# Two-layer trunk: dilated attention, gated recurrence, FFNs and adaptive normalisation

A Trainium2 kernel in raw Bass, and a series of changes to it. Each change is traced through the code, then its result is given.

The kernel runs an attention layer and a gated recurrent layer over 256 tokens, each followed by a feed-forward block. The sync queue streams 126 weight units into three `raw` slots; the scalar and vector engines split each unit into a high and a low part, and the PE multiplies them. Beside this, the gpsimd queue loads `ada_w`, the vector engine accumulates 96 `ada_op` steps into two `acc` buffers, and the PE reduces each finished block with `reduce_task` into a PSUM bank that `ada_evac` or `ada_row` empties. Explicit semaphores order the engines: `split` frees a `raw` slot, `ada_used` counts accumulations, `ada_red` counts reductions and `ada_ev` counts evacuations.

## The inputs

The reference program's inputs, by name, type and shape:

~~~text
x: float32 [1, 256, 1024]
c: float32 [1, 1024]
rel_bias: float32 [32, 24]
ada_w: float32 [2, 1024, 6144]
ada_b: float32 [2, 6144]
norm_mix: float32 [2, 1024]
norm_ffn: float32 [2, 1024]
attn_w_qkv: float32 [1, 1024, 9216]
attn_w_out: float32 [1, 1024, 1024]
attn_q_gain: float32 [1, 3, 128]
attn_k_gain: float32 [1, 3, 128]
hgrn_w_in: float32 [1, 1024, 4096]
hgrn_w_out: float32 [1, 1024, 1024]
hgrn_gnorm: float32 [1, 128]
hgrn_lower_bounds: float32 [2, 1024]
ffn_w1: float32 [2, 1024, 2816]
ffn_w3: float32 [2, 1024, 2816]
ffn_w2: float32 [2, 2816, 1024]
~~~

## The kernel

This version passes the check below. Parts that the changes do not touch are left out, as marked.

~~~python
from contextlib import ExitStack
import numpy as np
import concourse.bass as bass
from concourse import mybir
ALU = mybir.AluOpType
ACT = mybir.ActivationFunctionType
AX_X = mybir.AxisListType.X
F32 = mybir.dt.float32
F32R = mybir.dt.float32r
I32 = mybir.dt.int32
P = 128
SEQ = 256
D = 1024
KC = D // P
T = SEQ // P
HEADS = 8
GROUPS = ((128, 1), (512, 4), (2048, 16))
NG = len(GROUPS)
BUCKETS = 32
MAX_DISTANCE = 2048
F = ((8 * D // 3 + 255) // 256) * 256
FC = 256
NF = F // FC
EPS = 1e-6
MASKED = -1e30
UNIT = 2048
RAW = 3
SPL = 3
AHEAD = 2
PAIRS = HEADS // 2
QU = 9
ADA_COLS = D
FIRST = 8
ADA_RING = 2
ADA_BLOCKS = 6 * D // ADA_COLS
ADA_LATE = 2 * KC + PAIRS * QU + 4
LEVELS = 8
PRODUCTS = LEVELS + 2
M_OUT0 = PAIRS * QU
M_FFN0 = M_OUT0 + 4
M_IN = M_FFN0 + 3 * NF
M_OUT1 = M_IN + 16
M_FFN1 = M_OUT1 + 4
UNITS = M_FFN1 + 3 * NF
def distance_table():
    table = np.zeros((NG * BUCKETS + NG, 2 * P + P - 1), np.float32)
    exact = BUCKETS // 2
    for g, (window, dil) in enumerate(GROUPS):
        for i in range(table.shape[1]):
            dist = 2 * P - 1 - i
            if dist < 0 or dist > window or dist % dil:
                table[NG * BUCKETS + g, i] = 1.0
                continue
            large = exact + int(np.log(max(dist, 1) / exact) / np.log(MAX_DISTANCE / exact) * (BUCKETS - exact))
            table[g * BUCKETS + (dist if dist < exact else min(large, BUCKETS - 1)), i] = 1.0
    return table
def mask_rows():
    rows = np.zeros((NG, NG * HEADS), np.float32)
    for g in range(NG):
        rows[g, g * HEADS:(g + 1) * HEADS] = MASKED
    return rows
# ... lines 62 to 69 left out
def gh(level):
    return 1 << (level - 1)
def hybrid_trunk(nc, a, out):
    TABLE = 2 * P + P - 1
    GH = NG * HEADS
    with ExitStack() as ctx:
        def sb(name, shape, dt=F32):
            return ctx.enter_context(nc.sbuf_tensor(name, shape, dt))
        def sem(name):
            return ctx.enter_context(nc.semaphore(name))
        bank = [ctx.enter_context(nc.psum_tensor(f"bank{i}", [P, 512], F32)) for i in range(8)]
# ... lines 81 to 138 left out
        def hidT(v, n):
            return v[:, 2 * (n % 2):2 * (n % 2) + 2, :]
        scratch = nc.dram_tensor("bias_rows", (GH, TABLE), F32, kind="Internal").ap()
# ... lines 142 to 145 left out
        names = """x_in rows_in masks_in rel_in tab_out out_done
            rounded split pe_unit
            pool_setup pool_chain
            cols_t cols_s cact_s lbd_s lb_s
            ada_used ada_half ada_red ada_ev adab_in0 adab_in1 ada_zero
            tab_mm tab_cp
            xn_ssq xn_ln xn_rstd xn_s xn_tr xn_aff xn_aff_s xn_hi xn_lo res
# ... lines 153 to 160 left out
        def cols_of(w, c0, n, k0, nk):
            return w.rearrange("(k p) n -> p k n", p=P)[:, k0:k0 + nk, c0:c0 + n]
        def pieces(m):
            if m < M_OUT0:
                pr, j = divmod(m, QU)
                w = a["attn_w_qkv"][0]
                col = lambda g, which: (3 * g + which) * D + pr * 256
                if j == 8:
                    return [(cols_of(w, col(2, 2), 256, 0, 8), 8, 0, 256)]
                k0 = 4 * (j % 2)
                left, right = ((j // 2, 0), (j // 2, 1)) if j < 6 else ((0, 2), (1, 2))
                return [(cols_of(w, col(*left), 256, k0, 4), 4, 0, 256), (cols_of(w, col(*right), 256, k0, 4), 4, 256, 256)]
            if M_IN <= m < M_OUT1:
                c, j = divmod(m - M_IN, 2)
                first = [1024, 0, 2048, 1536, 512, 2560, 3072, 3584][c]
                return [(cols_of(a["hgrn_w_in"][0], first, 512, 4 * j, 4), 4, 0, 512)]
            for base, w in ((M_OUT0, a["attn_w_out"][0]), (M_OUT1, a["hgrn_w_out"][0])):
                if base <= m < base + 4:
                    return [(cols_of(w, 0, 1024, 2 * (m - base), 2), 2, 0, 1024)]
            layer, r = (0, m - M_FFN0) if m < M_IN else (1, m - M_FFN1)
            kind, j = ffn_step(r)
            if kind == 2:
                return [(cols_of(a["ffn_w2"][layer], 0, 1024, 2 * j, 2), 2, 0, 1024)]
            return [(cols_of(a["ffn_w1"][layer], j * FC, FC, 4 * kind, 4), 4, 0, FC),
                    (cols_of(a["ffn_w3"][layer], j * FC, FC, 4 * kind, 4), 4, FC, FC)]
        def ffn_step(r):
            if r < 2:
                return r, 0
            if r == 3 * NF - 1:
                return 2, NF - 1
            j, k = divmod(r + 1, 3)
            return (k, j) if k < 2 else (2, j - 1)
        def hidden_after(r):
            kind, j = ffn_step(r)
            return 0 if r == 2 else j + 1 if kind == 2 and j < NF - 1 else None
        need, came = [], [0] * RAW
        for m in range(UNITS):
            came[m % RAW] += 16 * len(pieces(m))
            need.append(came[m % RAW])
        def load_bias(sp, h):
            if h >= 2:
                sp.wait_ge(s["att_nm"], 2 * (h - 1))
            skewed = bass.AP(scratch.tensor, h * TABLE, [[1, P], [HEADS * TABLE, NG], [1, SEQ]])
            sp.dma_start(bias[:, h % 2], skewed).then_inc(bias_in[h % 2], 16)
        @block.sync
        def _(sp):
            sp.dma_start(x[:], a["x"][0].rearrange("(t p) d -> p t d", p=P)).then_inc(s["x_in"], 16)
            for n, (name, r0, nr) in enumerate(ROWS):
                src = a[name].rearrange(ROW_AP[name], d=P)
                sp.dma_start(rows[r0:r0 + nr, :], src).then_inc(s["rows_in"], 16)
            for g in range(NG):
                sp.wait_ge(s["pool_setup"], 4)
                sp.dma_start(rel3[g * BUCKETS:(g + 1) * BUCKETS, g * HEADS:(g + 1) * HEADS],
                             a["rel_bias"][:, g * HEADS:(g + 1) * HEADS]).then_inc(s["rel_in"], 16)
            sp.dma_start(rel3[NG * BUCKETS:, :], a["mask_rows"]).then_inc(s["rel_in"], 16)
            sp.dma_start(tabw, a["distance_table"]).then_inc(s["rel_in"], 16)
            for m in range(UNITS):
                if m == 0:
                    sp.wait_ge(s["ada_used"], KC + 1)
                if m >= RAW:
                    sp.wait_ge(s["split"], m - RAW + 1)
                for src, nk, c0, n in pieces(m):
                    slot = raw[:, m % RAW, :].rearrange("p (k n) -> p k n", k=nk)
                    sp.dma_start(slot[:, :, c0:c0 + n], src).then_inc(raw_in[m % RAW], 16)
                if m == 2:
                    sp.dma_start(masks[:], a["pair_masks"]).then_inc(s["masks_in"], 16)
                    sp.wait_ge(s["tab_cp"], 1)
                    sp.dma_start(scratch, tabT).then_inc(s["tab_out"], 16)
                    sp.wait_ge(s["tab_out"], 16)
                    load_bias(sp, 0)
                    load_bias(sp, 1)
                for h in range(2, HEADS):
                    if m == QU * (h // 2 + 1) + 4 * (h % 2):
                        load_bias(sp, h)
            for t in range(T):
                sp.wait_ge(s["res"], 4 * 3 + 2 * (t + 1))
                sp.dma_start(out[0, t * P:(t + 1) * P, :], x[:, t]).then_inc(s["out_done"], 16)
            sp.wait_ge(s["out_done"], 16 * T)
        @block.gpsimd
        def _(pool):
            pool.memset(ident[:], 0.0).then_inc(s["pool_setup"], 1)
            pool.memset(ones[:], 1.0).then_inc(s["pool_setup"], 1)
            pool.memset(eps[:], EPS).then_inc(s["pool_setup"], 1)
            pool.memset(rel3, 0.0).then_inc(s["pool_setup"], 1)
            pool.wait_ge(s["pool_setup"], 1)
            pool.affine_select(out=ident[:], in_=ident[:], compare_op=ALU.not_equal, fill=1.0, base=0,
                               pattern=[[-1, P]], channel_multiplier=1).then_inc(s["pool_setup"], 1)
            for n in range(2 * ADA_BLOCKS * KC):
                layer, b, k = n // (ADA_BLOCKS * KC), n // KC % ADA_BLOCKS, n % KC
                if k == 0:
                    blk = ADA_BLOCKS * layer + b
                    if blk >= 2:
                        pool.wait_ge(s["ada_red"], tasks_until(blk - 2))
                        pool.memset(acc[:, blk % 2], 0.0).then_inc(s["ada_zero"], 1)
                    pool.wait_ge(s["ada_zero"], max(1, blk))
                    pool.dma_start(acc[0:1, blk % 2, :], a["ada_b"][layer:layer + 1, b * ADA_COLS:(b + 1) * ADA_COLS]
                                   ).then_inc(s[f"adab_in{blk % 2}"], 16)
                if n < 2 * KC:
                    if n >= FIRST:
                        pool.wait_ge(s["ada_used"], n - FIRST + 1)
                    pool.dma_start(first_w[n % FIRST], a["ada_w"][layer, k * P:(k + 1) * P, b * ADA_COLS:(b + 1) * ADA_COLS]
                                   ).then_inc(first_in[n % FIRST], 16)
                    continue
                if n >= 2 * KC + ADA_RING:
                    pool.wait_ge(s["ada_used"], n - ADA_RING + 1)
                pool.dma_start(ada_w[:, n % ADA_RING], a["ada_w"][layer, k * P:(k + 1) * P, b * ADA_COLS:(b + 1) * ADA_COLS]
                               ).then_inc(ada_in[n % ADA_RING], 16)
            def rec_diff(half, level):
                E, G = rE[:, level % 2], rG[half]
# ... lines 270 to 287 left out
        PURE = PAIRS * QU
        def chunk_end(n):
            pr, c = divmod(n, 5)
            return pr * QU + (2 * c + 2 if c < 4 else 9)
        def blocks_of(qt):
            return [(g, kt) for g in range(NG) for kt in range(qt + 1)]
        LATE = 4 * (PAIRS - 1)
        def second(J):
            return J > LATE and J % 2 == 1
        def before(J):
            return J - 1 if J > LATE else J
        def probs(J):
            return (part(9216, [384]), part(9600, [384])) if second(J) else (prob, probT)
        def stat(J, i):
            c = (48 if second(J) else 24) + i
            return small[:, c:c + 1]
        def score_bank(J):
            return bank[6] if second(J) else bank[4]
        def out_bank(J):
            return bank[6][:, 384:512] if second(J) else bank[7][:, 0:P]
        @block.tensor
        def _(pe):
# ... lines 310 to 327 left out
            def norm_t(q, t):
                pe.wait_ge(s["xn_s"], 2 * q + t + 1)
                if q and t:
                    pe.wait_ge(s["ada_ev"], pv[1])
                for g in range(2):
                    for k in range(4):
# ... lines 334 to 336 left out
            def first_units(q, m, dst):
                for t in range(T):
                    for j in range(2):
# ... lines 340 to 342 left out
                        unit(m + j, hT_hi, hT_lo, 4, 4 * j, 512, dst, j == 0, j == 1, tiles=(t,))
            pv = [0, 0]
            def reduce_task(r, b=7):
                blk, kind, half = TASKS[r]
                pe.wait_ge(s["ada_used"], KC * (blk + 1))
                if r:
                    pe.wait_ge(s["ada_ev"], r)
                if pv[0]:
                    pe.wait_ge(s["ot_ev"], pv[0])
                pv[1] = r + 1
                src = acc[:, blk % 2, :]
                if kind == "row":
# ... lines 355 to 365 left out
            for t in range(T):
                norm_t(0, t)
            pe.wait_ge(s["ada_used"], KC)
            for r in range(2):
                reduce_task(r, 3)
            pe.wait_ge(s["tab_cp"], 1)
            def qkv_unit(m):
                pr, j = divmod(m, QU)
                n = 5 * pr + min(j // 2, 4)
                if j % 2 == 0 and n >= 2:
                    c = (n - 2) % 5
# ... lines 377 to 415 left out
            def att_values(J):
# ... lines 417 to 419 left out
                if J:
                    pe.wait_ge(s["ot_ev"], before(J))
                pe.wait_ge(s["ada_ev"], pv[1])
                pv[0] = J + 1
                todo = blocks_of(qt)
                for i, (g, kt) in enumerate(todo):
# ... lines 426 to 429 left out
            def qkv_extra(m):
                pr, j = divmod(m, QU)
                if pr >= 1:
                    J = 4 * (pr - 1) + j // 2
# ... lines 434 to 448 left out
            Y = [[bank[0], bank[1]], [bank[2], bank[3]]]
            def out_tile(v, t):
                unit(M_OUT0 + v, oT_hi, oT_lo, 2, 2 * v, 512, Y, v == 0, False, tiles=(t,))
# ... lines 452 to 476 left out
            def ffn(f, base):
                q = 2 * f + 1
                if f == 0:
                    reduce_task(AT_NORM[q][0])
                norm_t(q, 0)
                if f == 0:
                    reduce_task(AT_NORM[q][1])
                first_units(q, base, [[bank[0]], [bank[1]]])
                for r in range(3 * NF):
                    kind, j = ffn_step(r)
                    n = NF * f + j
                    if kind < 2 and j == 0:
                        pass
                    elif kind < 2:
                        if kind == 0 and j > 1:
                            pe.wait_ge(s["f_hid"], n)
                        unit(base + r, hT_hi, hT_lo, 4, 4 * kind, 512, [[bank[4]], [bank[5]]], kind == 0, kind == 1)
                    else:
                        pe.wait_ge(s["f_lo"], n + 1)
                        unit(base + r, hidT(oT_hi, n), hidT(oT_lo, n), 2, 0, 512, Y, j == 0, j == NF - 1,
                             tile_done="y_first" if j == NF - 1 else None)
                    jt = hidden_after(r)
                    if jt is not None:
                        n = NF * f + jt
                        pe.wait_ge(s["f_hid"], n + 1)
                        if n:
                            pe.wait_ge(s["f_lo"], n)
                        for k in range(2):
                            for t in range(T):
                                mm = nc.tensor.transpose(bank[6][:, k * SEQ + t * P:k * SEQ + (t + 1) * P],
                                                         hid[:, t, k * P:(k + 1) * P], ident[:])
                        mm.then_inc(s["f_tr"], 1)
                    if f == 0:
                        for task in tasks_at(M_FFN0 + r):
                            reduce_task(task)
            ffn(0, M_FFN0)
            reduce_task(AT_NORM[2][0])
            norm_t(2, 0)
            reduce_task(AT_NORM[2][1])
            def rec_transposes(n):
                pe.wait_ge(s["r_nat"], (1, 2, 4, 5)[n])
                if n:
                    pe.wait_ge(s["r_tev"], n)
                else:
                    pe.wait_ge(s["ada_ev"], pv[1])
                for h in range(4):
                    for t in range(T):
                        mm = nc.tensor.transpose(bank[6 + h // 2][:, h % 2 * SEQ + t * P:h % 2 * SEQ + (t + 1) * P],
                                                 nat[:, t, h * P:(h + 1) * P], ident[:])
                mm.then_inc(s["r_tr"], 1)
            def rec_product(half, o):
                level = o - 1
                dst = bank[4 + o % 2]
                if o < 2:
                    pe.wait_ge(s["r_tev"], 2 * half + 2)
                    pe.wait_ge(s["r_k"], half + 1)
                    q_, k_ = rq[half], rk[half]
                else:
                    pe.wait_ge(s["r_q"], LEVELS * half + level)
                    q_ = k_ = rZ[:, level % 2]
                if o == 1:
                    pe.wait_ge(s["r_X"], half) if half else None
                elif half or o:
                    pe.wait_ge(s["r_A"], (LEVELS + 1) * half + max(o - 1, 0))
                for h in range(4):
                    if o < 2:
                        tok = slice(h * SEQ + o * P, h * SEQ + (o + 1) * P)
                        mm = nc.tensor.matmul(dst[:, h * P:(h + 1) * P], k_[:, tok], q_[:, tok], start=True, stop=True)
                        continue
                    if level == LEVELS:
                        mm = nc.tensor.matmul(dst[:, h * P:(h + 1) * P], k_[:, h * SEQ:h * SEQ + P],
                                              q_[:, h * SEQ + P:(h + 1) * SEQ], start=True, stop=True)
                        continue
                    for t in range(T):
                        tok = slice(h * SEQ + t * P, h * SEQ + (t + 1) * P)
                        y = dst[:, (4 * t + h) * 64:(4 * t + h + 1) * 64]
                        n = gh(level)
                        cols_t = q_[:, tok].rearrange("p (b two h) -> p b two h", two=2, h=n)[:, :, 1, :]
                        y = y.rearrange("p (b h) -> p b h", h=n)
# ... lines 556 to 578 left out
            for step in range(16):
# ... lines 580 to 583 left out
                if c:
                    unit(M_IN + step, hT_hi, hT_lo, 4, 4 * j, 512, [[bank[b]], [bank[b + 1]]], j == 0, j == 1)
                elif j == 0:
                    first_units(2, M_IN, [[bank[0]], [bank[1]]])
                    reduce_task(15)
                if step in TRANSPOSED:
# ... lines 590 to 611 left out
        def _(act):
            count = {}
            def copy(dst, src):
                return nc.scalar.activation(dst, src, ACT.Copy)
# ... lines 616 to 622 left out
            def ada_row(r):
# ... lines 624 to 626 left out
                dst = late_gate if (layer, what) == (1, 5) else gate[:, what // 5, :]
                copy(dst[:, half:half + 512], bank[7][:]).then_inc(s["ada_ev"], 1)
            def rsqrt(dst, src, ln_sem, out_sem, n, scale):
                nc.scalar.activation(dst, src, ACT.Ln, bias=eps[:, 0:1], scale=scale).then_inc(s[ln_sem], 1)
                act.wait_ge(s[ln_sem], n + 1)
                nc.scalar.activation(dst, dst, ACT.Exp, scale=-0.5).then_inc(s[out_sem], 1)
# ... lines 633 to 645 left out
            def norm_round(q, t):
# ... lines 647 to 649 left out
                if q == 0:
                    act.wait_ge(s["ada_ev"], 2)
                for kc in range(4, KC):
                    i = nc.scalar.activation(hT[:, kc, cut], bank[5 + 2 * t][:, (kc - 4) * P:(kc - 3) * P],
# ... lines 654 to 679 left out
            def qk_rsqrt(n):
                act.wait_ge(s["qk_red"], n + 1)
                if n:
                    act.wait_ge(s["qk_norm"], n)
                rsqrt(small[:, 16:24], small[:, 8:16], "qk_ln", "qk_rstd", n, 1.0 / P)
# ... lines 685 to 705 left out
            def att_exp(J):
                w = 768 if J % 2 == 0 else 384
                act.wait_ge(s["att_nm"], J + 1)
                pr_ = probs(J)[0][:, 0:w]
                nc.scalar.activation(pr_, pr_, ACT.Exp, bias=stat(J, 2), accum_out=stat(J, 3)).then_inc(s["att_p"], 1)
# ... lines 711 to 720 left out
            def att_out(J):
                h, qt = J // 2, 1 - J % 2
                act.wait_ge(s["att_pv"], J + 1)
                copy(oT_hi[:, h, qt * P:(qt + 1) * P], out_bank(J)[:, ::-1]).then_inc(s["ot_hi"], 1)
            def qkv_extra(m):
# ... lines 726 to 730 left out
                if pr >= 1:
                    J = 4 * (pr - 1) + j // 2
# ... lines 733 to 764 left out
            def ffn(f, base):
                norm_stats(2 * f + 1, 0)
                if f == 0:
                    ada_row(AT_NORM[1][0])
                norm_round(2 * f + 1, 0)
                norm_stats(2 * f + 1, 1)
                if f == 0:
                    ada_row(AT_NORM[1][1])
                nc.scalar.preload_act_table(ACT.Silu)
                norm_round(2 * f + 1, 1)
                for r in range(3 * NF):
                    kind, j = ffn_step(r)
                    round_unit(base + r + AHEAD)
                    if kind == 1:
                        n = NF * f + j
                        act.wait_ge(s["pe_unit"], base + r + 1)
                        if n:
                            act.wait_ge(s["f_hid"], n)
                        for t in range(T):
                            i = nc.scalar.activation(sil[:, t], bank[(4 if j else 0) + t][:, 0:FC], ACT.Silu)
                        i.then_inc(s["f_sil"], 1)
                    jt = hidden_after(r)
                    if jt is not None:
                        n = NF * f + jt
                        act.wait_ge(s["f_tr"], n + 1)
                        if n >= 2:
                            act.wait_ge(s["pe_unit"], base_of(n - 2) + 1)
                        copy(hidT(oT_hi, n), bank[6][:].rearrange("p (k t) -> p k t", k=2)).then_inc(s["f_hi"], 1)
            ffn(0, M_FFN0)
            nc.scalar.preload_act_table_set("natural_log_exp_and_others")
            norm_stats(2, 0)
# ... lines 796 to 799 left out
            def rec_exp(half, level):
                n = LEVELS * half + level - 1
                act.wait_ge(s["r_D"], n + 1)
                nc.scalar.activation(rE[:, level % 2], rE[:, level % 2], ACT.Exp).then_inc(s["r_E"], 1)
            def rec_cross(half):
                act.wait_ge(s["r_mm"], PRODUCTS * (half + 1))
                if half:
                    act.wait_ge(s["r_o"], 2)
                copy(Am[:, 2], bank[5][:]).then_inc(s["r_X"], 1)
# ... lines 809 to 816 left out
            def rec_rsqrt(half):
                act.wait_ge(s["r_ored"], 2 * half + 2)
                c = 8 * half
                rsqrt(small[:, 48 + c:56 + c], small[:, 32 + c:40 + c], "r_oln", "r_orstd", half, 1.0 / P)
            def rec_out_round(half, t):
                act.wait_ge(s["r_otr"], 2 * half + t + 1)
                nc.scalar.activation(oT_hi[:, 4 * half:4 * half + 4, t * P:(t + 1) * P],
                                     bank[6 + t][:].rearrange("p (h t) -> p h t", t=P), ACT.Copy,
                                     scale=cols[:, GNORM0:GNORM0 + 1]).then_inc(s["r_ohi"], 1)
# ... lines 826 to 834 left out
            def rec_log(half):
                act.wait_ge(s["r_fg"], half + 1)
                if half:
                    act.wait_ge(s["r_G"], half)
                nc.scalar.activation(logf, forget, ACT.Ln).then_inc(s["r_ln"], 1)
            def rec_chunk(c):
                act.wait_ge(s["pe_unit"], M_IN + 2 * c + 2)
                b = 2 * (c % 2)
                if c in (1, 3, 4):
# ... lines 844 to 858 left out
            for step in range(16):
# ... lines 860 to 863 left out
                for half, o in products_at(step):
                    if o >= 2:
                        rec_exp(half, o - 1)
                round_unit(M_IN + step + AHEAD)
                if step == 9:
                    rec_transposed(2)
# ... lines 870 to 891 left out
        def _(dve):
            def fp(v):
                return v.bitcast(F32)
            def split_unit(m):
                if m >= UNITS:
                    return
                dve.wait_ge(s["rounded"], m + 1)
                nc.vector.tensor_tensor(wlo[:, m % SPL, :], raw[:, m % RAW, :], fp(whi[:, m % SPL, :]), ALU.subtract
                                        ).then_inc(s["split"], 1)
            def ada_op(n):
                blk, k = divmod(n, KC)
                if n < 2 * KC:
                    w = first_w[n % FIRST]
                    dve.wait_ge(first_in[n % FIRST], 16 * (n // FIRST + 1))
                else:
                    w = ada_w[:, n % ADA_RING]
                    dve.wait_ge(ada_in[n % ADA_RING], 16 * ((n - 2 * KC) // ADA_RING + 1))
                if k == 0:
                    dve.wait_ge(s[f"adab_in{blk % 2}"], 16 * (blk // 2 + 1))
                if n < 2 * KC:
                    for half, signal in enumerate(("ada_half", "ada_used")):
                        if n:
                            dve.wait_ge(s[signal], n)
                        cut = slice(half * 512, (half + 1) * 512)
                        nc.vector.scalar_tensor_tensor(out=acc[:, blk % 2, cut], in0=w[:, cut],
                                                       scalar=cact[:, k:k + 1], in1=acc[:, blk % 2, cut],
                                                       op0=ALU.mult, op1=ALU.add).then_inc(s[signal], 1)
                    return
                dve.wait_ge(s["ada_used"], n)
                nc.vector.scalar_tensor_tensor(out=acc[:, blk % 2], in0=w, scalar=cact[:, k:k + 1],
                                               in1=acc[:, blk % 2], op0=ALU.mult, op1=ALU.add
                                               ).then_inc(s["ada_used"], 1)
            def ada_evac(r, b=7):
                blk, kind, half = TASKS[r]
                layer = blk // ADA_BLOCKS
                dve.wait_ge(s["ada_red"], r + 1)
                src = bank[b][:, 0:KC]
                what = blk % ADA_BLOCKS
                if what in (2, 5):
                    dst = late_gate if (layer, what) == (1, 5) else gate[:, what // 5, :]
                    i = nc.vector.tensor_copy(dst[:, half:half + 512], bank[b][:])
                elif what in (0, 3):
                    i = nc.vector.tensor_copy(mod_b[:, layer, what // 3], src)
                else:
                    i = scale_gain(layer, what // 4, src)
                i.then_inc(s["ada_ev"], 1)
            def scale_gain(layer, sub, src):
                g = cols[:, NORM0 + (2 * sub + layer) * KC:NORM0 + (2 * sub + layer + 1) * KC]
                return nc.vector.scalar_tensor_tensor(out=mod_a[:, layer, sub], in0=src, scalar=1.0, in1=g,
                                                      op0=ALU.add, op1=ALU.mult)
# ... lines 942 to 953 left out
            def norm_scale(q, t):
                dve.wait_ge(s["xn_rstd"], 2 * q + t + 1)
                refine(small[:, 2 + t:3 + t], small[:, t:t + 1], 1, 4 + 2 * t, 1.0 / D)
                nc.vector.tensor_scalar(xn[:, t], x[:, t], small[:, 2 + t:3 + t], None, ALU.mult
                                        ).then_inc(s["xn_s"], 1)
# ... lines 959 to 966 left out
            def norm_rest(q, t):
                for g in range(2):
                    dve.wait_ge(s["xn_hi"], 4 * q + 2 * t + g + 1)
                    v = lambda y: y[:, 4 * g:4 * g + 4, t * P:(t + 1) * P]
                    nc.vector.tensor_tensor(v(hT_lo), v(hT), fp(v(hT_hi)), ALU.subtract).then_inc(s["xn_lo"], 1)
            def boundary(q, last_unit):
                residual(q - 1, last_unit, range(3))
                if q == 2:
                    ada_evac(AT_NORM[2][0])
                norm_scale(q, 0)
                residual(q - 1, last_unit, range(3, 4))
                norm_affine(q, 0)
                norm_rest(q, 0)
                split_unit(last_unit + AHEAD)
                norm_scale(q, 1)
                norm_affine(q, 1)
                norm_rest(q, 1)
# ... lines 984 to 1010 left out
            for n in range(2 * KC):
# ... lines 1012 to 1017 left out
                if n == 12:
                    ada_evac(0, 3)
            split_unit(0)
            ada_evac(1, 3)
            dve.wait_ge(s["ada_ev"], 2)
            for t in range(T):
                norm_affine(0, t)
# ... lines 1025 to 1046 left out
            def att_max(J):
# ... lines 1048 to 1052 left out
                if qt:
                    nc.vector.tensor_tensor_reduce(prob[:, 0:512].rearrange("p (g k) -> p g k", g=2),
                                                   bank[4][:].rearrange("p (g k) -> p g k", g=2),
                                                   bias[:, h % 2, 0:2, :], 1.0, -3e38, ALU.add, ALU.max,
                                                   stat(J, 0))
                    nc.vector.tensor_tensor_reduce(prob[:, 512:768], bank[5][:, 0:256], bias[:, h % 2, 2, :], 1.0,
                                                   -3e38, ALU.add, ALU.max, stat(J, 1)).then_inc(s["att_m"], 1)
                    dve.wait_ge(s["att_m"], J + 1)
                    nc.vector.tensor_scalar(stat(J, 2), stat(J, 0), stat(J, 1), -1.0, ALU.max, ALU.mult
                                            ).then_inc(s["att_nm"], 1)
                else:
                    nc.vector.tensor_tensor_reduce(probs(J)[0][:, 0:384].rearrange("p (g k) -> p g k", g=3),
                                                   score_bank(J)[:, 0:384].rearrange("p (g k) -> p g k", g=3),
                                                   bias[:, h % 2, :, P:2 * P], 1.0, -3e38, ALU.add, ALU.max,
                                                   stat(J, 0)).then_inc(s["att_m"], 1)
                    dve.wait_ge(s["att_m"], J + 1)
# ... lines 1069 to 1084 left out
            def qkv_extra(m):
                pr, j = divmod(m, QU)
                J = 4 * (pr - 1) + j // 2
# ... lines 1088 to 1099 left out
            for m in range(PURE):
                split_unit(m + AHEAD)
                qkv_extra(m)
                for r in tasks_at(m):
                    ada_evac(r)
            split_unit(M_OUT0 + AHEAD)
            for J in (LATE, LATE + 1):
# ... lines 1107 to 1113 left out
                att_out(J)
            for J in (LATE + 2, LATE + 3):
                att_max(J)
            for J in (LATE + 2, LATE + 3):
                att_normalise(J)
            split_unit(M_OUT0 + 2 + AHEAD)
            for n in range(2, 4):
                ada_op(ADA_LATE - 4 + n)
            for J in (LATE + 2, LATE + 3):
                att_out(J)
            def ffn(f, base):
                q = 2 * f + 1
                boundary(q, base - 1)
                for r in range(3 * NF):
                    kind, j = ffn_step(r)
                    if r < 3 * NF - 1:
                        split_unit(base + r + AHEAD)
                    if kind == 1:
                        n = NF * f + j
                        dve.wait_ge(s["f_sil"], n + 1)
                        if n:
                            dve.wait_ge(s["f_tr"], n)
                        for t in range(T):
                            h1 = bank[(4 if j else 0) + t]
                            i = nc.vector.tensor_tensor(hid[:, t], h1[:, FC:2 * FC], sil[:, t], ALU.mult)
                        i.then_inc(s["f_hid"], 1)
                    jt = hidden_after(r)
                    if jt is not None:
                        n = NF * f + jt
                        dve.wait_ge(s["f_hi"], n + 1)
                        nc.vector.tensor_tensor(hidT(oT_lo, n), bank[6][:].rearrange("p (k t) -> p k t", k=2),
                                                fp(hidT(oT_hi, n)), ALU.subtract).then_inc(s["f_lo"], 1)
                    if f == 0:
                        rest = 2 * ADA_BLOCKS * KC - ADA_LATE
                        for n in range(rest * max(r - 1, 0) // 31, min(rest * r // 31, rest)):
                            ada_op(ADA_LATE + n)
                        for task in tasks_at(M_FFN0 + r):
                            ada_evac(task)
            ffn(0, M_FFN0)
            boundary(2, M_IN - 1)
            nc.vector.memset(Am, 0.0).then_inc(s["r_zero"], 1)
            dve.wait_ge(s["r_zero"], 1)
            def rec_gates(half):
                dve.wait_ge(s["r_tev"], 2 * half + 1)
                dve.wait_ge(s["lbd_s"], 2)
                for h in range(4):
                    c = 4 * half + h
                    cut = slice(h * SEQ, (h + 1) * SEQ)
                    i = nc.vector.tensor_scalar(forget[:, cut], rk[half][:, cut], lb[:, 1, c:c + 1],
                                                lb[:, 0, c:c + 1], ALU.mult, ALU.add)
                i.then_inc(s["r_fg"], 1)
                dve.wait_ge(s["r_fg"], half + 1)
                nc.vector.tensor_scalar(rk[half], forget, -1.0, 1.0, ALU.mult, ALU.add).then_inc(s["r_k"], 1)
                dve.wait_ge(s["r_k"], half + 1)
                dve.wait_ge(s["r_ln"], half + 1)
                for h in range(4):
                    for t in range(T):
                        cut = slice(h * SEQ + t * P, h * SEQ + (t + 1) * P)
                        i = nc.vector.tensor_tensor_scan(rG[half][:, cut], logf[:, cut], logf[:, cut], 0.0, ALU.add,
                                                         ALU.bypass)
                i.then_inc(s["r_G"], 1)
            def rec_scale(half, level):
                dve.wait_ge(s["r_E"], LEVELS * half + level)
                if level > 2:
                    dve.wait_ge(s["r_mm"], PRODUCTS * half + level)
                elif half:
                    dve.wait_ge(s["r_mm"], PRODUCTS * half - 2 + level)
                if level == 1:
                    dve.wait_ge(s["r_tev"], 2 * half + 2)
                h = gh(level)
                v = lambda y: y.rearrange("p (b two h) -> p b two h", two=2, h=h)
                E = v(rE[:, level % 2])
                Z = v(rZ[:, level % 2])
                nc.vector.tensor_tensor(Z[:, :, 0, :], v(rk[half])[:, :, 0, :], E[:, :, 0, :], ALU.mult)
                nc.vector.tensor_tensor(Z[:, :, 1, :], v(rq[half])[:, :, 1, :], E[:, :, 1, :], ALU.mult
                                        ).then_inc(s["r_q"], 1)
# ... lines 1190 to 1209 left out
                c = 32 + 8 * half + 4 * t
                nc.vector.tensor_reduce(small[:, c:c + 4], sq[:, t].rearrange("p (h d) -> p h d", d=P), AX_X, ALU.add
                                        ).then_inc(s["r_ored"], 1)
            def rec_gate(half, t):
                dve.wait_ge(s["r_orstd"], half + 1)
                if t == 0:
                    c = 8 * half
                    refine(small[:, 48 + c:56 + c], small[:, 32 + c:40 + c], 8, 8, 1.0 / P)
                dve.wait_ge(s["r_oev"], 2 * half + t + 1)
                dve.wait_ge(s["r_nat"], 7 + half)
                for h in range(4):
                    cut = slice((4 * half + h) * P, (4 * half + h + 1) * P)
                    c = 48 + 8 * half + 4 * t + h
                    i = nc.vector.scalar_tensor_tensor(out=rV[:, t, cut], in0=rV[:, t, cut], scalar=small[:, c:c + 1],
                                                       in1=gates[:, t, cut], op0=ALU.mult, op1=ALU.mult)
                i.then_inc(s["r_on"], 1)
            def rec_out_rest(half, t):
                dve.wait_ge(s["r_ohi"], 2 * half + t + 1)
                cut = slice(t * P, (t + 1) * P)
                nc.vector.scalar_tensor_tensor(out=oT_lo[:, 4 * half:4 * half + 4, cut],
                                               in0=bank[6 + t][:].rearrange("p (h t) -> p h t", t=P),
                                               scalar=cols[:, GNORM0:GNORM0 + 1],
                                               in1=fp(oT_hi[:, 4 * half:4 * half + 4, cut]),
                                               op0=ALU.mult, op1=ALU.subtract).then_inc(s["r_olo"], 1)
            dve.wait_ge(s["masks_in"], 16)
            for step in range(16):
                scales = [(half, o - 1) for half, o in products_at(step) if o >= 2]
                takes = [(half, o) for half, o in products_at(step - 1) if o < PRODUCTS - 1]
                for n in range(2):
                    if n < len(takes):
                        rec_take(*takes[n])
                    if n < len(scales):
                        rec_scale(*scales[n])
                split_unit(M_IN + step + AHEAD)
                if step == 1:
                    ada_evac(15)
                if step in (3, 9):
                    rec_gates(step // 9)
                for t in range(T):
                    if step == 13:
                        rec_squares(0, t)
                    if step == 14:
                        rec_gate(0, t)
                    if step == 15:
                        rec_out_rest(0, t)
            for half, o in products_at(15):
                if o < PRODUCTS - 1:
                    rec_take(half, o)
            split_unit(M_OUT1 + AHEAD)
            split_unit(M_OUT1 + 1 + AHEAD)
            for t in range(T):
                rec_squares(1, t)
            for t in range(T):
                rec_gate(1, t)
            for t in range(T):
                rec_out_rest(1, t)
            split_unit(M_OUT1 + 2 + AHEAD)
            ffn(1, M_FFN1)
            residual(3, UNITS - 1, range(4))
ROWS = [("c", 0, 8), ("norm_mix", 8, 16), ("norm_ffn", 24, 16), ("attn_q_gain", 40, 3), ("attn_k_gain", 43, 3),
        ("hgrn_lower_bounds", 46, 16), ("hgrn_gnorm", 62, 1)]
ROW_AP = {"c": "a (k d) -> (a k) d", "norm_mix": "a (k d) -> (a k) d", "norm_ffn": "a (k d) -> (a k) d",
          "attn_q_gain": "a g d -> (a g) d", "attn_k_gain": "a g d -> (a g) d",
          "hgrn_lower_bounds": "a (k d) -> (a k) d", "hgrn_gnorm": "a d -> a d"}
ROW_AP = {k: v for k, v in ROW_AP.items()}
NROWS = 63
NORM0, GAIN0, LB0, GNORM0 = 8, 40, 46, 62
TASKS = [(blk, kind, c0) for blk in range(2 * ADA_BLOCKS)
         for kind, c0 in ([("row", 0), ("row", 512)] if blk % ADA_BLOCKS in (2, 5) else [(KC, 0)])]
def tasks_until(block):
    return sum(1 for t in TASKS if t[0] <= block)
def tasks_at(m):
    late = {3: [8], 8: [9], 14: [10], 15: [11], 20: [12]}
    return {9: [2], 10: [3], 18: [4], 26: [5]}.get(m, []) + late.get(m - M_FFN0, [])
AT_NORM = {1: (6, 7), 2: (13, 14)}
TRANSPOSED = (2, 4, 8, 10)
def products_at(step):
    half, first = (0, 5) if step < 11 else (1, 11)
    return [(half, 2 * (step - first) + i) for i in range(2)] if first <= step < first + 5 else []
def base_of(n):
    f, j = divmod(n, NF)
    return (M_FFN0, M_FFN1)[f] + (3 * (j + 1) + 1 if j < NF - 1 else 3 * NF - 1)
_INS = ["x", "c", "rel_bias", "ada_w", "ada_b", "norm_mix", "norm_ffn", "attn_w_qkv", "attn_w_out", "attn_q_gain",
        "attn_k_gain", "hgrn_w_in", "hgrn_w_out", "hgrn_gnorm", "hgrn_lower_bounds", "ffn_w1", "ffn_w3", "ffn_w2"]
def kernel(**inputs):
    import numpy as _np
    import concourse.bacc as _bacc
    from concourse import mybir as _mybir
    from concourse.bass_utils import run_bass_kernel_spmd as _run
    nc = _bacc.Bacc("TRN2", target_bir_lowering=False, num_devices=1)
    data = {name: _np.ascontiguousarray(inputs[name]) for name in _INS}
    data |= {"distance_table": distance_table(), "mask_rows": mask_rows(), "pair_masks": pair_masks()}
    arrays, args = {}, {}
    for name, v in data.items():
        arrays[f"in_{name}_dram"] = v
        args[name] = nc.dram_tensor(f"in_{name}_dram", v.shape, _mybir.dt.from_np(v.dtype), kind="ExternalInput").ap()
    out = nc.dram_tensor("out_0_dram", (1, SEQ, D), F32, kind="ExternalOutput").ap()
    hybrid_trunk(nc, args, out)
    r = _run(nc, [arrays], core_ids=[0])
    return r.results[0]["out_0_dram"]
~~~

## The check

Each version is built for the chip and then run in the instruction-level simulator with its race detector on. The run must end, and the outputs must be finite and agree with the reference within bounds. A version can fail by a data race (a PSUM bank conflict among them), a semaphore race, a deadlock, NaN or inf, wrong values, a read of memory that it has not written, or a refusal by the build. The simulator fills memory that was never written with NaN and refuses most reads of bytes that still belong to an earlier tile.

## Change 1, to the kernel above

~~~diff
--- before.py
+++ after.py
@@ -216,7 +216,7 @@
             sp.dma_start(tabw, a["distance_table"]).then_inc(s["rel_in"], 16)
             for m in range(UNITS):
                 if m == 0:
-                    sp.wait_ge(s["ada_used"], KC + 1)
+                    sp.wait_ge(s["ada_used"], KC + 2)
                 if m >= RAW:
                     sp.wait_ge(s["split"], m - RAW + 1)
                 for src, nk, c0, n in pieces(m):
@@ -1145,7 +1145,7 @@
                                                 fp(hidT(oT_hi, n)), ALU.subtract).then_inc(s["f_lo"], 1)
                     if f == 0:
                         rest = 2 * ADA_BLOCKS * KC - ADA_LATE
-                        for n in range(rest * max(r - 1, 0) // 31, min(rest * r // 31, rest)):
+                        for n in range(rest * max(r - 1, 0) // 29, min(rest * r // 29, rest)):
                             ada_op(ADA_LATE + n)
                         for task in tasks_at(M_FFN0 + r):
                             ada_evac(task)
@@ -1279,7 +1279,7 @@
 def tasks_until(block):
     return sum(1 for t in TASKS if t[0] <= block)
 def tasks_at(m):
-    late = {3: [8], 8: [9], 14: [10], 15: [11], 20: [12]}
+    late = {3: [8], 7: [9], 13: [10], 14: [11], 19: [12]}
     return {9: [2], 10: [3], 18: [4], 26: [5]}.get(m, []) + late.get(m - M_FFN0, [])
 AT_NORM = {1: (6, 7), 2: (13, 14)}
 TRANSPOSED = (2, 4, 8, 10)
~~~

The change raises the sync queue's `ada_used` wait before unit 0 to `KC + 2`, paces the `ada_op` calls by 29 instead of 31, and moves tasks 9 to 12 one FFN step earlier. Two things are to be checked: whether each moved `reduce_task` has its `ada_used` count reached without vector work that waits on it, and whether `ada_used` reaches `KC + 2` without the held loads.

`ADA_LATE` is 56 and `rest` is 40, so the vector queue has issued `56 + 40 * r // 29` operations when step `r` comes to `tasks_at`. Task 9 (block 7) waits for 64, and step 7 has issued 65. Tasks 10 and 11 (block 8) wait for 72, and step 13 has issued 73. Task 12 (block 9) waits for 80, and step 19 has issued 82.

Operations 64, 72, 80 and 88 open blocks 8 to 11 at steps 7, 13, 19 and 24. Their `acc` refills need `ada_red` 9, 10, 12 and 13, completed by tasks 8, 9, 11 and 12 at steps 3, 7, 14 and 19. Each is an earlier step, so no reduction waits on work behind itself.

`KC + 2` is 10, which needs operations 8 and 9. They wait for `first_in[0]` and `first_in[1]` at 32 and `adab_in1` at 16, all raised by gpsimd loads that need `ada_used` 1 and 2 and `ada_zero` 1. `split_unit(0)` follows their loop, so ten is reached without a `raw` load.

Verdict: it passes the check.

Result: the version passed the check.

## Change 2, to the kernel above

This one passes the check and is taken as given; later changes start from it.

~~~diff
--- before.py
+++ after.py
@@ -517,8 +517,6 @@
                 pe.wait_ge(s["r_nat"], (1, 2, 4, 5)[n])
                 if n:
                     pe.wait_ge(s["r_tev"], n)
-                else:
-                    pe.wait_ge(s["ada_ev"], pv[1])
                 for h in range(4):
                     for t in range(T):
                         mm = nc.tensor.transpose(bank[6 + h // 2][:, h % 2 * SEQ + t * P:h % 2 * SEQ + (t + 1) * P],
@@ -1145,12 +1143,13 @@
                                                 fp(hidT(oT_hi, n)), ALU.subtract).then_inc(s["f_lo"], 1)
                     if f == 0:
                         rest = 2 * ADA_BLOCKS * KC - ADA_LATE
-                        for n in range(rest * max(r - 1, 0) // 31, min(rest * r // 31, rest)):
+                        for n in range(rest * max(r - 1, 0) // 29, min(rest * r // 29, rest)):
                             ada_op(ADA_LATE + n)
                         for task in tasks_at(M_FFN0 + r):
                             ada_evac(task)
             ffn(0, M_FFN0)
             boundary(2, M_IN - 1)
+            ada_evac(15)
             nc.vector.memset(Am, 0.0).then_inc(s["r_zero"], 1)
             dve.wait_ge(s["r_zero"], 1)
             def rec_gates(half):
@@ -1241,8 +1240,6 @@
                     if n < len(scales):
                         rec_scale(*scales[n])
                 split_unit(M_IN + step + AHEAD)
-                if step == 1:
-                    ada_evac(15)
                 if step in (3, 9):
                     rec_gates(step // 9)
                 for t in range(T):
@@ -1279,8 +1276,8 @@
 def tasks_until(block):
     return sum(1 for t in TASKS if t[0] <= block)
 def tasks_at(m):
-    late = {3: [8], 8: [9], 14: [10], 15: [11], 20: [12]}
-    return {9: [2], 10: [3], 18: [4], 26: [5]}.get(m, []) + late.get(m - M_FFN0, [])
+    late = {3: [8], 7: [9], 12: [10], 13: [11], 18: [12]}
+    return {9: [2], 10: [3], 18: [4], 26: [5], M_IN: [15]}.get(m, []) + late.get(m - M_FFN0, [])
 AT_NORM = {1: (6, 7), 2: (13, 14)}
 TRANSPOSED = (2, 4, 8, 10)
 def products_at(step):
~~~

## Change 3, on top of change 2

~~~diff
--- before.py
+++ after.py
@@ -216,7 +216,7 @@
             sp.dma_start(tabw, a["distance_table"]).then_inc(s["rel_in"], 16)
             for m in range(UNITS):
                 if m == 0:
-                    sp.wait_ge(s["ada_used"], KC + 1)
+                    sp.wait_ge(s["ada_used"], KC + 2)
                 if m >= RAW:
                     sp.wait_ge(s["split"], m - RAW + 1)
                 for src, nk, c0, n in pieces(m):
@@ -1276,8 +1276,8 @@
 def tasks_until(block):
     return sum(1 for t in TASKS if t[0] <= block)
 def tasks_at(m):
-    late = {3: [8], 7: [9], 12: [10], 13: [11], 18: [12]}
-    return {9: [2], 10: [3], 18: [4], 26: [5], M_IN: [15]}.get(m, []) + late.get(m - M_FFN0, [])
+    late = {3: [8], 8: [9], 14: [10], 15: [11], 20: [12]}
+    return {9: [2], 10: [3], 18: [4], 26: [5]}.get(m, []) + late.get(m - M_FFN0, [])
 AT_NORM = {1: (6, 7), 2: (13, 14)}
 TRANSPOSED = (2, 4, 8, 10)
 def products_at(step):
~~~

The change raises the sync queue's first `ada_used` wait to `KC + 2`, returns tasks 9 to 12 to their later steps, and removes the `M_IN` entry, keeping the divisor 29. Two things are to be checked: whether no `ada_op` needs an `acc` refill whose `ada_red` count comes from a `reduce_task` behind it, and whether `ada_used` reaches `KC + 2` without the held loads.

The gpsimd queue refills `acc` for block `blk` only after `ada_red` reaches `tasks_until(blk - 2)`. With divisor 29, operations 64, 72, 80 and 88, the first of blocks 8 to 11, are late indices 8, 16, 24 and 32, issued at steps 7, 13, 19 and 24. They need counts 9, 10, 12 and 13, which end with tasks 8, 9, 11 and 12. Those are now at steps 3, 8, 15 and 20, each before the step that needs it.

In the other direction, tasks 9, 10 and 12 wait for `ada_used` 64, 72 and 80, reached by steps 6, 12 and 18, ahead of steps 8, 14 and 20. Neither side waits on something behind it. `ada_evac(15)` and `reduce_task(15)` are called directly, so they do not use the removed entry.

For `KC + 2` = 10, operations 8 and 9 wait for `first_in[0]` and `first_in[1]` at 32 and `adab_in1` at 16. The gpsimd queue issues those loads on `ada_used` 1 and 2 and `ada_zero` 1. `split_unit(0)` comes after the loop, so the held loads are not needed.

Verdict: it passes the check.

Result: the version passed the check.

## Change 4, on top of change 2

~~~diff
--- before.py
+++ after.py
@@ -216,7 +216,7 @@
             sp.dma_start(tabw, a["distance_table"]).then_inc(s["rel_in"], 16)
             for m in range(UNITS):
                 if m == 0:
-                    sp.wait_ge(s["ada_used"], KC + 1)
+                    sp.wait_ge(s["ada_used"], KC + 2)
                 if m >= RAW:
                     sp.wait_ge(s["split"], m - RAW + 1)
                 for src, nk, c0, n in pieces(m):
~~~

The change raises the count of `ada_used` that the sync queue awaits before loading unit 0 from `KC + 1` to `KC + 2`. Two things are to be checked: whether the `ada_op` calls up to that count depend on no load issued behind the wait, and whether the count still covers every `first_w` read that `KC + 1` placed before the loads into `raw`.

`ada_used` counts the second half of each early `ada_op`, so 10 means operations 0 to 9. Operation 8 waits for `first_in[0]` at 32 and `adab_in1` at 16; operation 9 waits for `first_in[1]` at 32. The gpsimd queue raises all three: its loads 8 and 9 await `ada_used` 1 and 2, and block 1's bias load awaits `ada_zero` 1, with no `ada_red` wait because `blk` is below 2. Operation 9 reads `cact[:, 1:2]`, which operation 1 has read. `split_unit(0)`, which takes a `raw` slot, follows the whole `range(2 * KC)` loop. Operations 8 and 9 therefore need no load behind the wait.

The version it starts from releases unit 0 at nine, after operation 8 has read `first_w[0]` a second time. The printed increments only raise `ada_used`, so ten implies nine. Every `first_w` read that nine placed before the loads into `raw` is still before them, and operation 9's read of `first_w[1]` joins them. Units 1 and 2 are issued by the same sync queue behind this wait, so they start no sooner either.

Verdict: it passes the check.

Result: the version passed the check.
